# A change to a kernel

A Trainium2 kernel in raw Bass. Each change is traced through the code before it is run; then its result is given, and at the end why.

## The inputs

From the reference program:

~~~python
D_MODEL = 1024
BATCH = 1
SEQ = 256
DEPTH = 1
D_MIX = D_MODEL
N_MIXERS = 4
GROUP_W = D_MIX // N_MIXERS
HEAD_DIM = 64
N_HEADS_GROUP = GROUP_W // HEAD_DIM
QK_SCALE = HEAD_DIM ** -0.5
POOL_WINDOWS = (2, 4, 8, 16)
POOL_CH = GROUP_W // len(POOL_WINDOWS)
MAX_WINDOW = 16
RWKV_DECAY_LORA = 64
RWKV_A_LORA = 64
RWKV_GATE_LORA = 128
RWKV_COLS = 3 * GROUP_W + RWKV_DECAY_LORA + RWKV_A_LORA + RWKV_GATE_LORA
RWKV_GN_EPS = 64e-5
GLA_GATE_LORA = 16
GLA_GATE_TAU = 16.0
GLA_COLS = 4 * GROUP_W + GLA_GATE_LORA
CHUNK = 64
D_IN = GROUP_W + 4 * GROUP_W + RWKV_COLS + GLA_COLS
D_FF = 2816
NORM_EPS = 1e-6
GATE_FLOOR = 1e-30
DEPTH_2 = 2
N_A = DEPTH_2 // 2
N_B = DEPTH_2 - N_A
LRU_WIDTH = D_MODEL
LRU_BLOCKS = 4
LRU_BW = LRU_WIDTH // LRU_BLOCKS
CONV_W = 4
LRU_C = 8.0
N_HEADS = 16
D_ATTN = N_HEADS * HEAD_DIM
Q_BLOCK = 128
EPS = 1e-6
_drawn_inputs = setup_inputs
def setup_inputs(seed=0):
    out = dict(first_inputs(seed))
    for name, value in second_inputs(seed + 1).items():
        if name != "x":
            out[name + "_2"] = value
    return out
def setup_inputs(seed=0):
    import zlib
    import numpy as np
    out = dict(_drawn_inputs(seed))
    spreads = {}
    factors = {'pool_b': 8.0,
     'rwkv_k_k': 4.322,
     'rwkv_ln_b': 8.0,
     'ffn1_norm_2': 8.0,
     'mix_norm_2': 4.854,
     'a_b_r_2': 8.0,
     'a_b_i_2': 8.0,
     'kv_norm_2': 14.572,
     'k_norm_2': 25.503,
     'q_norm_2': 24.534,
     'ffn2_norm_2': 8.0,
     'a_conv_b_2': 2.989}
    for name, (base, spread) in spreads.items():
        noise = np.random.default_rng([zlib.crc32(name.encode()), seed]).standard_normal(out[name].shape)
        drawn = base * np.exp(spread * noise) if base else spread * noise
        out[name] = __import__('jax').numpy.asarray(drawn.astype(out[name].dtype))
    for name, factor in factors.items():
        out[name] = (out[name] * factor).astype(out[name].dtype)
    return out
~~~

## The kernel

This version passes the check below. Parts that the changes do not touch are left out, as marked.

~~~python
import concourse.bass as bass
from concourse import mybir
from contextlib import ExitStack
import math
F32 = mybir.dt.float32
F32R = mybir.dt.float32r
U32 = mybir.dt.uint32
ALU = mybir.AluOpType
ACT = mybir.ActivationFunctionType
P = 128
SEQ = 256
D = 1024
KD = D // P
# ... lines 14 to 17 left out
HD = 64
QK_SCALE = HD ** -0.5
NORM_EPS = 1e-6
# ... lines 21 to 23 left out
CHUNK = 64
# ... lines 25 to 27 left out
RING = 6
VERSIONS = 10
# ... lines 30 to 36 stand in the diff
HALF = D // 2
NEAR = HALF // P
PAIR = 2 * P
# ... lines 40 to 45 left out
GROUPS = [(0, 1, 2, 3), (4, 5, 6, 7), (8, 9, 10, 11), (12, 13, 14, 15), (16, 17, 18, 19), (20, 21)]
# ... lines 47 to 61 left out
RAW_ROWS = {"lru_out": 4, "attn_out": 2}
def plan_blocks():
    first, stored, kinds, at = {}, {}, [], 0
    def add(phase, names, in_hbm=None):
        nonlocal at
        first[phase], stored[phase] = len(kinds), at
# ... lines 68 to 80 left out
    add("q_in", ["split_in"] * 8)
    add("attn_out", ["rows"] * RAW_ROWS["attn_out"] + ["split_out"] * (8 - RAW_ROWS["attn_out"]))
# ... lines 83 to 89 stand in the diff
Y_SPLIT = [sum(KINDS[n] != "rows" for n in range(FIRST[phase], LAST[phase])) for phase in ("mix_out", "lru_out", "attn_out")]
Y_BEFORE = {"mix_out": 0, "lru_out": Y_SPLIT[0], "attn_out": Y_SPLIT[0] + Y_SPLIT[1]}
UPDATES_BEFORE = {"ffn_a": 0, "ffn_b": 2, "ffn_c": 4, "ffn_d": 6, "ffn_e": 7, "ffn_f": 9}
CONST_WIDTHS = [
    ("g_ffn_a", KD), ("g_mix", KD), ("g_ffn_b", KD), ("g_ffn_c", KD), ("g_lru", KD), ("g_ffn_d", KD),
# ... lines 95 to 105 left out
    at, out = 0, {}
# ... lines 107 to 133 left out
def slot(n):
    return n % RING
# ... lines 136 to 140 left out
    return HALF if KINDS[n] in ("near", "far_short") else BLK
# ... lines 142 to 150 left out
class Chain:
    def __init__(self, engine, sem):
        self.engine, self.sem, self.count = engine, sem, 0
    def __call__(self, ins):
        ins.then_inc(self.sem, 1)
        self.count += 1
        self.engine.wait_ge(self.sem, self.count)
def build(nc, x_in, blocks, consts, out):
    ctx = ExitStack()
    with ctx:
        def sb(name, shape, dt=F32):
            return ctx.enter_context(nc.sbuf_tensor(name, shape, dt))
        def sem(name):
            return ctx.enter_context(nc.semaphore(name))
        raw = sb("raw", [P, RING, BLK])
        splits_at = nc.sbuf_base
        w_hi = sb("w_hi", [P, RING, BLK], F32R)
        w_lo = sb("w_lo", [P, RING, BLK], F32R)
# ... lines 169 to 180 left out
        rstd = sb("rstd", [P, SEQ])
        rms = sb("rms", [P, SEQ])
        rstd_col = sb("rstd_col", [P, TB])
        table = sb("table", [1, 8])
# ... lines 185 to 188 left out
        ps = ctx.enter_context(nc.psum_tensor("ps", [P, 8, 512], F32))
# ... lines 190 to 198 left out
        def const(name, i=None, width=1):
            at, w = CONST_AT[name]
            if i is None:
                return cst[:, at:at + w]
            return cst[:, at + i * width:at + (i + 1) * width]
        arrived = [sem(f"arrived{s}") for s in range(RING)]
        hi_ready = [sem(f"hi_ready{s}") for s in range(RING)]
        lo_ready = [sem(f"lo_ready{s}") for s in range(RING)]
# ... lines 207 to 212 stand in the diff
        acc_done = sem("acc_done")
        sq_ready = sem("sq_ready")
        sum_ready = sem("sum_ready")
        total_ready = sem("total_ready")
        rms_ready = sem("rms_ready")
        first_rstd_ready = sem("first_rstd_ready")
        scaled_ready = sem("scaled_ready")
        rstd_ready = sem("rstd_ready")
        xn_hi_ready = sem("xn_hi_ready")
        xn_lo_ready = sem("xn_lo_ready")
        xs_ready = sem("xs_ready")
        low_taken = sem("low_taken")
        halves_added = sem("halves_added")
# ... lines 226 to 232 stand in the diff
        pool_chain = sem("pool_chain")
        gained_squares = arena[:, 13004:13004 + TB * D].rearrange("p (a b) -> p a b", a=4)
# ... lines 235 to 240 stand in the diff
            return gain_both[:, k:k + 1] if name == "both" else const(name, k)
        def pair_of_x(a):
            return x[:, 2 * a:2 * a + 2, :].rearrange("p k t -> p (k t)")
        def carve(at, *shape, of=None):
# ... lines 245 to 247 left out
            piece = (arena if of is None else of)[:, at:at + size]
# ... lines 249 to 286 left out
        lb = sb("lb", [P, 8])
# ... lines 288 to 303 left out
        state = [None] + [carve(4104 + 128 * i, 2, HD, of=in_splits) for i in range(3)]
        state_dec = carve(4104 + 384, 2, HD, of=in_splits)
        o_r, dev, t_r = (carve(512 * i, 2, SEQ) for i in range(3))
# ... lines 307 to 313 stand in the diff
            "rw_lv rw_lv_out rw_wt rw_wt_out rw_ut rw_ut_out rw_u rw_u_out rw_st rw_st_out rw_o rw_o_out rw_mean rw_dev "
            "rw_var rw_gn_root").split()}
        def need(engine, name, value):
            engine.wait_ge(ev[name], value)
# ... lines 318 to 326 left out
        sp = sb("sp", [P, 4, KD])
# ... lines 328 to 337 left out
        weights = [carve(7954 + 768 * i, 6, P) for i in range(2)]
        weights_t = [carve(9490 + 768 * i, 6, P) for i in range(2)]
# ... lines 340 to 346 stand in the diff
        @block.sync
        def _(sp):
            sp.dma_start(cst[:, 0:FIRST_CONSTS], consts[:, 0:FIRST_CONSTS]).then_inc(gains_loaded, 16)
# ... lines 350 to 356 stand in the diff
                before = n - RING
                if is_split(before):
                    sp.wait_ge(lo_ready[slot(n)], nth_split(before))
                else:
                    sp.wait_ge(used[slot(n)], nth(before))
# ... lines 362 to 368 left out
                if KINDS[n] == "near":
                    c = NFC - 1 if at == NEAR_LAST else (at - 2 * LEAD) // 3 if at < near_block(FFN_STEPS) else at - near_block(FFN_STEPS) + FFN_STEPS
                    sp.dma_start(raw[:, slot(n), 0:HALF], blocks[h0 + stored_down(c), :, 0:HALF])\
                        .then_inc(arrived[slot(n)], 16)
                elif KINDS[n].startswith("far"):
# ... lines 374 to 376 left out
                    cols = slice(HALF + PAIR * (i // len(GROUPS)), HALF + PAIR * (i // len(GROUPS) + 1))
                    sp.dma_start(raw[:, slot(n), 0:PAIR * len(group)].rearrange("p (o m) -> p o m", m=PAIR),
                                 blocks[start:stop:(3 if len(group) == 4 else 1), :, cols].rearrange("o p m -> p o m"))\
# ... lines 380 to 385 stand in the diff
            for a in range(4):
                sp.wait_ge(x_ready, 4 * (VERSIONS - 1) + a + 1)
                sp.dma_start(out[:, 2 * a:2 * a + 2, :], x[:, 2 * a:2 * a + 2, :]).then_inc(stored, 16)
            sp.wait_ge(stored, 16 * 4)
        @block.gpsimd
        def _(pool):
# ... lines 392 to 397 stand in the diff
                ins.then_inc(lo_ready[slot(n)], 1)
            chain = Chain(pool, pool_chain)
            def mixer_tables():
                pool.wait_ge(const_loaded, 16)
                pool.wait_ge(rstd_ready, 2)
                nc.gpsimd.tensor_scalar(go_on[:, :, :], const("scan_one").rearrange("p (a b) -> p a b", b=CHUNK + 1), -1.0, 1.0,
                                        ALU.mult, ALU.add).then_inc(ev["folds"], 1)
# ... lines 405 to 411 left out
                ins.then_inc(ev["folds"], 1)
                for k in range(2):
                    nc.gpsimd.memset(k_dec[k][:, :, :], 0.0)
                for k in range(2):
                    nc.gpsimd.memset(decay_from[k][:, :, :], 1.0)
                    nc.gpsimd.memset(scores[k][:, :, :], 0.0).then_inc(ev["folds"], 1)
            def pooling():
# ... lines 419 to 430 left out
                ins.then_inc(ev["pool_ready"], 1)
                need(pool, "pool_ready", 1)
            for phase in ORDER:
# ... lines 434 to 437 left out
                if phase in ("lru_in", "lru_mid"):
                    for n in range(n0, LAST[phase]):
                        if is_split(n):
                            lo(n)
                if phase in ("kv", "q_in"):
                    for n in range(n0, LAST[phase]):
# ... lines 444 to 449 stand in the diff
                    for c in range(LEAD, NFC):
                        lo(n0 + gate_block(c))
                        if not up_on_vector(c):
                            lo(n0 + gate_block(c) + 1)
# ... lines 454 to 457 left out
        def _(act):
            chain = Chain(act, act_chain)
            state = {"next": 0, "norms": 0, "taken": 0}
            end = NRING
            def hi(n):
                act.wait_ge(arrived[slot(n)], 16 * nth(n))
                if n >= RING and is_split(n - RING):
                    act.wait_ge(used[slot(n)], nth(n) - 1)
                cols = slice(0, columns_of(n))
                nc.scalar.activation(w_hi[:, slot(n), cols], raw[:, slot(n), cols], ACT.Copy)\
                    .then_inc(hi_ready[slot(n)], 1)
            def hi_until(n):
                while state["next"] <= min(n, end - 1):
                    if is_split(state["next"]):
                        hi(state["next"])
                    state["next"] += 1
            def preload(func):
                chain(nc.scalar.activation(table[:, 0:4], table[:, 4:8], func))
            def norm(version, gains, then=ACT.Silu, after=None, late=(), behind=None):
# ... lines 477 to 496 left out
                preload(ACT.Sqrt)
                if behind:
                    hi_until(behind)
                state["norms"] += 1
# ... lines 501 to 512 stand in the diff
            def first_norm():
                def square(a):
                    nc.scalar.activation(squares(a, "g_ffn_a"), pair_of_x(a), ACT.Square).then_inc(sq_ready, 1)
# ... lines 516 to 527 stand in the diff
                hi_until(5)
                act.wait_ge(total_ready, state["norms"])
                nc.scalar.activation(rms[:, :], ps[:, 3, 0:SEQ], ACT.Sqrt, scale=1.0 / D, bias=const("norm_eps"))\
                    .then_inc(rms_ready, 1)
# ... lines 532 to 540 left out
            def take_low(f, n0, c):
                tile_up, b = n0 + gate_block(c) + 1, 4 + 2 * (c % 2)
                act.wait_ge(used[slot(tile_up)], nth(tile_up))
                nc.scalar.activation(low_part[:, :, :], ps[:, b:b + 2, SEQ:], ACT.Copy).then_inc(low_taken, 1)
# ... lines 545 to 555 left out
            def mixer_one():
                def in_place(taken, ap, func):
                    need(act, "proj_out", taken)
                    nc.scalar.activation(ap, ap, func).then_inc(ev["fn_done"], 1)
                def inverse_root(out_ap, src, features, eps, name):
                    chain(nc.scalar.activation(out_ap, src, ACT.Ln, scale=1.0 / features, bias=eps))
                    nc.scalar.activation(out_ap, out_ap, ACT.Exp, scale=-0.5).then_inc(ev[name], 1)
                def tokens(i, dst, b):
                    need(act, "rw_tok", i)
                    nc.scalar.activation(dst[:, :, :], bank(b), ACT.Copy).then_inc(ev["rw_tok_out"], 1)
# ... lines 566 to 574 left out
                for c in range(2):
                    ins = nc.scalar.activation(rate[:, 4 * c:4 * c + 4, 1:],
                                               bank(4)[:, c, :].rearrange("p (a b) -> p a b", b=CHUNK), ACT.Sigmoid, bias=const("w0", c))
# ... lines 578 to 584 stand in the diff
                nc.scalar.activation(flat(inv_cum).rearrange("p (a b) -> p a b", b=CHUNK), total_rate[:, :, 1:], ACT.Exp, scale=kappa)\
                    .then_inc(ev["rw_inv"], 1)
                need(act, "rw_kk_max", 1)
                chain(nc.scalar.activation(sq[:, :, :], sq[:, :, :], ACT.Ln))
                nc.scalar.activation(sq[:, :, :], sq[:, :, :], ACT.Exp, scale=-0.5).then_inc(ev["rw_kk_rn"], 1)
# ... lines 590 to 593 left out
                nc.scalar.activation(gate_abs[:, :, :], gate_abs[:, :, :], ACT.Ln, bias=1.0).then_inc(ev["gla_ln"], 1)
# ... lines 595 to 597 left out
                nc.scalar.activation(lv[:, :, :], bank(3), ACT.Copy).then_inc(ev["rw_lv_out"], 1)
# ... lines 599 to 602 left out
                nc.scalar.activation(v_rows[0][:, :, :], bank(2), ACT.Copy).then_inc(ev["vt_out"], 1)
# ... lines 604 to 615 left out
                nc.scalar.activation(u[:, :, :], bank(5), ACT.Copy, scale=-1.0).then_inc(ev["rw_ut_out"], 1)
# ... lines 617 to 619 left out
                nc.scalar.activation(v_rows[1][:, :, :], bank(2), ACT.Copy).then_inc(ev["vt_out"], 1)
                in_place(27, hgrn_in["gate"][:, :, :], ACT.Sigmoid)
                need(act, "rw_o", 1)
                nc.scalar.activation(o_r[:, :, :], bank(4), ACT.Copy).then_inc(ev["rw_o_out"], 1)
# ... lines 624 to 628 left out
            def lru():
# ... lines 630 to 654 left out
                def root(half):
                    fours = slice(4 * half, 4 * half + 4)
                    need(act, "lru_m", half + 1)
                    nc.scalar.activation(lru_t[:, fours, :], lru_t[:, fours, :], ACT.Sqrt).then_inc(ev["lru_root"], 1)
                def gelu(half):
                    need(act, "lru_z", half + 1)
                    fours = slice(4 * half, 4 * half + 4)
                    nc.scalar.activation(gelu_z[:, fours, :], gelu_z[:, fours, :], ACT.Sigmoid,
                                         scale=2 * math.sqrt(2 / math.pi)).then_inc(ev["lru_gelu"], 1)
                need(act, "lru_abs", 1)
                chain(nc.scalar.activation(sp[:, 1, :], sp[:, 0, :], ACT.Exp, scale=-1.0))
                nc.scalar.activation(sp[:, 1, :], sp[:, 1, :], ACT.Ln, bias=1.0).then_inc(ev["lru_ln"], 1)
# ... lines 667 to 698 left out
            def y_high(phase, tiles, i, made):
                need(act, made, i + 1)
                nc.scalar.activation(xn[:, i, 0, :], tiles[:, i, :], ACT.Copy).then_inc(ev["y_hi"], 1)
# ... lines 702 to 705 left out
            def heads_root(k, a):
                need(act, "heads_n", 4 * (k - 1) + a + 1)
                nc.scalar.activation(sq_heads[a][:, :, :], bank(4 + a if k == 1 else 2 + a % 2), ACT.Sqrt, scale=1.0 / HD,
                                     bias=const("norm_eps")).then_inc(ev["heads_root"], 1)
# ... lines 710 to 727 left out
            def attention():
                out_rows = FIRST["attn_out"]
                hi_until(FIRST["q_in"] + KD - 1)
                def token_roots(first, last):
                    need(act, "q_sums", last + 1)
                    nc.scalar.activation(q_inv[:, first:last + 1, :, :, :].rearrange("p a t i j -> p (a t i j)"),
                                         ps[:, 7 if first == 3 else 2, 8 * first:8 * last + 8],
                                         ACT.Sqrt, scale=1.0 / HD, bias=const("norm_eps")).then_inc(ev["q_root"], 1)
                heads_square(2, 0)
                heads_square(2, 1)
                token_roots(0, 1)
# ... lines 739 to 745 stand in the diff
                    if c >= 2:
                        need(act, "at_w", c - 1)
                    for out_ap, scale in ((stick[c % 2][:, :, :], QK_SCALE), (pass_on[c % 2][:, :, 0:P], -QK_SCALE)):
                        ins = nc.scalar.activation(out_ap.rearrange("p (b m) s -> p b m s", b=2), z, ACT.Sigmoid, scale=scale)
                    ins.then_inc(ev["at_sig"], 1)
                def output(c):
                    need(act, "at_o", c + 1)
                    nc.scalar.activation(y[:, c, :], bank(6 + c % 2)[:, 0, :], ACT.Copy).then_inc(ev["at_y"], 1)
# ... lines 754 to 758 left out
                for c in range(KD):
# ... lines 760 to 762 left out
                    nc.scalar.activation(weights_t[c % 2][:, :, :].rearrange("p (b m) s -> p b (m s)", b=2),
                                         ps[:, 4:6, 0:3 * P], ACT.Copy).then_inc(ev["at_wt_out"], 1)
# ... lines 765 to 772 left out
                hi_until(out_rows + 5)
                output(KD - 1)
                for i in range(4, KD):
                    if i >= 6:
# ... lines 777 to 783 stand in the diff
                lambda: first_norm(),
                lambda: ffn(0, FIRST["ffn_a"]),
                lambda: (act.wait_ge(const_loaded, 16), norm(1, "g_mix", ACT.Exp, after="ffn_a"), mixer_one()),
                lambda: norm(2, "g_ffn_b", late=(0, FIRST["ffn_b"] + 3, FIRST["ffn_b"] + 4)),
# ... lines 788 to 800 left out
        def _(v):
            chain = Chain(v, dve_chain)
            x_tiles, xn_tiles, sums_done, norms, roots = [0], [0], [0], [0], [0]
            def lo(n):
                v.wait_ge(hi_ready[slot(n)], nth_split(n))
# ... lines 806 to 811 stand in the diff
                    v.wait_ge(xn_hi_ready, xn_tiles[0])
                    halves = halves_of(gains)
                    nc.vector.scalar_tensor_tensor(halves[:, k, 1, :], x[:, k, :], gain(gains, k), halves[:, k, 0, :],
                                                   ALU.mult, ALU.subtract).then_inc(xn_lo_ready, 1)
            def add_squares(a, gains):
                v.wait_ge(sq_ready, 4 * norms[0] + a + 1)
# ... lines 818 to 829 left out
            def next_x(scale, gains=None, last_block=None):
# ... lines 831 to 842 left out
                            low_halves(gains, a - 1)
                        add_squares(a - 1, gains)
# ... lines 845 to 856 stand in the diff
                if gains in FFN_OF:
                    add_halves(FFN_OF[gains], 0)
                def reciprocal(out_ap):
                    roots[0] += 1
# ... lines 861 to 877 stand in the diff
                nc.vector.tensor_tensor(gate_up[:, :, :], ps[:, b:b + 2, 0:SEQ], low_part[:, :, :], ALU.add)\
# ... lines 879 to 902 left out
            def end_ffn(n0, scale, gains):
# ... lines 904 to 933 left out
                prepare(3)
# ... lines 935 to 940 stand in the diff
                ins.then_inc(x_ready, 1)
                x_tiles[0] += 1
                v.wait_ge(x_ready, x_tiles[0])
            def signal(ins, name):
                ins.then_inc(ev[name], 1)
                sent[name] = sent.get(name, 0) + 1
                v.wait_ge(ev[name], sent[name])
# ... lines 948 to 961 left out
                signal(make(y[:, tile, :]), "y_ready")
# ... lines 963 to 1005 left out
            def mixer_one():
# ... lines 1007 to 1016 left out
                chain(nc.vector.memset(rate[:, :, 0:1], 0.0))
# ... lines 1018 to 1024 stand in the diff
                        chain(tt(state_dec[:, :, :], state[q - 1][:, :, :], by, ALU.mult))
                    need(v, "rw_st", q)
# ... lines 1027 to 1239 left out
                signal(tt(xn[:, i, 1, :], tiles[:, i, :], xn[:, i, 0, :], ALU.subtract), "y_lo")
# ... lines 1241 to 1317 left out
            def heads_finish(k, a, dst, by):
                need(v, "heads_root", 4 * (k - 1) + a + 1)
                both = slice(2 * a, 2 * a + 2)
# ... lines 1321 to 1332 left out
                signal(nc.vector.tensor_copy(rstd_col[:, :], ps[:, 3, 0:TB]), "col_out")
# ... lines 1334 to 1338 left out
            def attention():
# ... lines 1340 to 1342 left out
                    for j in range(2):
                        chain(nc.vector.memset(buf[:, 3 * j, P:], 1.0))
# ... lines 1345 to 1351 stand in the diff
                signal(ins, "at_mask")
                lo(n0 + 5)
# ... lines 1354 to 1359 left out
                def scaled_queries(a):
                    need(v, "heads_n", 4 + a + 1)
                    both = slice(2 * a, 2 * a + 2)
# ... lines 1363 to 1390 left out
                lo(FIRST["attn_out"] + 5)
                for i in range(4, KD):
# ... lines 1393 to 1400 stand in the diff
                next_x(scale, gains, LAST[phase] - 1)
            def whole_ffn(f, phase, gains, meanwhile=None):
                ffn(f, FIRST[phase], meanwhile)
                assert x_tiles[0] == 4 * UPDATES_BEFORE[phase]
# ... lines 1405 to 1421 left out
        def _(pe):
            pe.wait_ge(ones_ready, 1)
# ... lines 1424 to 1426 left out
            def three_products(where, hi, lo, both, opens, closes):
                high = both[:, 0, :]
                if not closes:
                    nc.tensor.matmul(where, hi, both.rearrange("p a t -> p (a t)"), start=opens, stop=False)
                ins = nc.tensor.matmul(where[:, 0:SEQ], lo, high, start=False, stop=False)
# ... lines 1432 to 1443 stand in the diff
                        if k == KD - 1:
                            ins.then_inc(used[slot(n)], 1)
                    if between and k == between[0]:
                        between[1]()
            def head_tiles(tiles, halves, after_norm=None, between=None):
                for k in range(KD):
                    if after_norm is not None:
                        pe.wait_ge(xn_lo_ready, KD * SPLIT_NORMS.index(after_norm) + k + 1)
                    for n, where in tiles:
                        if k == 0:
                            pe.wait_ge(lo_ready[slot(n)], nth_split(n))
# ... lines 1455 to 1462 left out
            def direct_tiles(tiles, after_norm=None, between=None):
                for k in range(KD):
                    if after_norm is not None:
                        pe.wait_ge(xs_ready, KD * DIRECT_GAINS.index(after_norm) + k + 1)
                    for n, where in tiles:
                        if k == 0:
                            pe.wait_ge(arrived[slot(n)], 16 * nth(n))
                        ins = nc.tensor.matmul(where, raw[:, slot(n), k * P:k * P + P], xs[:, k, :],
                                               start=k == 0, stop=k == KD - 1)
                        if k == KD - 1:
                            ins.then_inc(used[slot(n)], 1)
                    if between and k == between[0]:
                        between[1]()
            norms = [0]
            def total_squares(both=False):
                norms[0] += 1
                pe.wait_ge(sum_ready, norms[0])
# ... lines 1480 to 1484 left out
                ins.then_inc(total_ready, 1)
            def near_products(n0, c):
                n = n0 + near_block(c)
                pe.wait_ge(lo_ready[slot(n)], nth_split(n))
# ... lines 1489 to 1492 left out
            def far_products(n0, i):
                n, pair_no = n0 + far_block(i), i // len(GROUPS)
                group = GROUPS[i % len(GROUPS)]
                pe.wait_ge(lo_ready[slot(n)], nth_split(n))
# ... lines 1497 to 1502 left out
            def add_direct(n, rhs, start=False, stop=False, outputs=range(KD)):
                pe.wait_ge(arrived[slot(n)], 16 * nth(n))
# ... lines 1505 to 1512 left out
            def output_rows(phase, i):
                n, split = FIRST[phase] + i, Y_BEFORE[phase] + i - RAW_ROWS[phase] + 1
                pe.wait_ge(hi_ready[slot(n)], nth_split(n))
                need(pe, "y_hi", split)
                for which in (((0, 1, 2),) if i == KD - 1 else ((0,), (1,), (2,))):
                    if 1 in which:
                        need(pe, "y_lo", split)
                    if 2 in which:
                        pe.wait_ge(lo_ready[slot(n)], nth_split(n))
# ... lines 1522 to 1529 left out
            def rows_tile(n, halves, start=False, stop=False):
                pe.wait_ge(lo_ready[slot(n)], nth_split(n))
# ... lines 1532 to 1540 left out
            def ffn(f, phase, total=total_squares):
                n0 = FIRST[phase]
                def bank_of(c):
                    return 4 + 2 * (c % 2)
                def gate_up(c):
                    if c >= 2:
                        pe.wait_ge(halves_added, NFC * f + c - 1)
                    feature_tiles([(n0 + gate_block(c), bank_of(c))])
                    feature_tiles([(n0 + gate_block(c) + 1, bank_of(c) + 1)])
                def down(c):
                    pe.wait_ge(h_ready, NFC * f + c + 1)
# ... lines 1552 to 1561 stand in the diff
                elif norm == "g_ffn_e":
                    for n, b in ((n0, bank_of(0)), (n0 + 1, bank_of(0) + 1), (n0 + 2, bank_of(1))):
                        feature_tiles([(n, b)], after_norm=norm)
                    total()
# ... lines 1566 to 1572 stand in the diff
                    gate_up(k + LEAD)
                down(NFC - 3)
# ... lines 1575 to 1577 left out
                for i in range(1, N_FAR):
                    if i == len(GROUPS):
                        pe.wait_ge(x_ready, 4 * UPDATES_BEFORE[phase] + 1)
                    far_products(n0, i)
                pe.wait_ge(x_ready, 4 * UPDATES_BEFORE[phase] + 3)
# ... lines 1583 to 1625 left out
            def attend_norm(k, per_head):
# ... lines 1627 to 1632 left out
                ins.then_inc(ev["on_done"], 1)
            def projections(n0, norm, total, spare):
                before = taken[0]
                taken[0] += total
                together = 2 if norm == "g_lru" else 4
                todo = iter(range(together, total))
                def products(tiles, **when):
                    if norm in DIRECT_GAINS:
                        direct_tiles(tiles, **when)
# ... lines 1642 to 1648 stand in the diff
                        if tile_before(i, spare):
                            need(pe, "proj_out", before + tile_before(i, spare))
                        if tile_bank(i, spare) == 3:
                            pe.wait_ge(rstd_ready, norms[0])
# ... lines 1653 to 1662 left out
            def mixer_one():
# ... lines 1664 to 1696 left out
                def new_state(q):
# ... lines 1698 to 1703 left out
                    for c in range(2):
                        for opens, lhs, rhs in ((True, b_tok, u), (False, k_tok, v_tok)):
                            for j in range(2):
                                cols = slice(c * P + HD * j, c * P + HD * j + HD)
# ... lines 1708 to 1710 left out
                def of_state(q):
                    t, own = q // 2, slice(CHUNK * (q % 2), CHUNK * (q % 2) + CHUNK)
                    need(pe, "rw_st_out", q)
                    for c in range(2):
                        for j in range(2):
# ... lines 1716 to 1722 stand in the diff
                for c in range(2):
                    ins = mm(bank(3)[:, c, :], const("w2a2")[64:128, c * P:c * P + P], rw[64:128, 6, :], start=True, stop=True)
# ... lines 1725 to 1821 left out
                ins.then_inc(ev["pool_done"], 1)
# ... lines 1823 to 1850 left out
                for closes, lhs, rhs in ((False, u, mrb_t), (True, v_tok, mrk_t)):
                    for t in range(TB):
                        for c in range(2):
                            for e in range(2):
                                for j in range(2):
                                    own, cols = slice(CHUNK * e, CHUNK * e + CHUNK), slice(c * P + HD * j, c * P + HD * j + HD)
# ... lines 1857 to 1875 left out
            def lru():
                before = taken[0]
                projections(FIRST["lru_in"], "g_lru", KD, LRU_SPARE)(KD - 2)
                def gates(b):
                    n = lru_gates_block(b)
                    need(pe, "lru_xc", 2 * b + 2)
                    pe.wait_ge(arrived[slot(n)], 16 * nth(n))
# ... lines 1883 to 1915 left out
            def shared_kv():
# ... lines 1917 to 1920 left out
                pe.wait_ge(rstd_ready, norms[0])
                for t in range(TB):
                    ins = mm(ps[:, 3, t:t + 1], rstd[0:1, t * P:t * P + P], const("all_ones")[0:1, 0:1], start=True, stop=True)
                ins.then_inc(ev["col_done"], 1)
# ... lines 1925 to 1932 left out
            def attention():
# ... lines 1934 to 1956 left out
                def logits(c):
# ... lines 1958 to 1974 left out
                def weighted_values(c):
# ... lines 1976 to 1988 left out
                    ins.then_inc(ev["at_o"], 1)
# ... lines 1990 to 2053 left out
def lay_out(inp):
    import numpy as np
    def features(w, cols=None):
# ... lines 2057 to 2078 left out
    blocks = np.concatenate([
# ... lines 2080 to 2087 left out
        at, w = CONST_AT[name]
# ... lines 2089 to 2150 left out
~~~

## The check

Each version is built for the chip and then run in the instruction-level simulator with its race detector on. The run must end, and the outputs must be finite and agree with the reference within bounds. A version can fail by a data race, a semaphore race, a deadlock, NaN or inf, wrong values, a read of memory that it has not written, or a refusal by the build. The simulator fills memory that was never written with NaN and refuses most reads of bytes that still belong to an earlier tile.

## Change 1, to the kernel above

~~~diff
--- before.py
+++ after.py
@@ -30,7 +30,7 @@
 BLK = 1024
 PIECE = 256
 LEAD = 3
-UNUSED_PRODUCTS = 11
+UNUSED_PRODUCTS = 9
 FFN_STEPS = NFC - LEAD
 EARLY_SUMS = (0, 1, 2, 3, 5)
 FFN_OF = {"g_ffn_a": 0, "g_ffn_b": 1, "g_ffn_d": 3, "g_ffn_f": 5}
@@ -83,7 +83,7 @@
     add("ffn_f", ffn_kinds(), 3 * NFC)
     return first, stored, kinds, at
 FIRST, STORED, KINDS, NBLK = plan_blocks()
-DVE_SPLITS = (1, 3)
+DVE_SPLITS = (0, 1, 2, 3, 5)
 NRING = len(KINDS)
 ORDER = list(FIRST)
 LAST = dict(zip(ORDER, list(FIRST.values())[1:] + [NRING]))
@@ -207,6 +207,9 @@
         used = [sem(f"used{s}") for s in range(RING)]
         x_loaded = [sem(f"x_loaded{a}") for a in range(4)]
         gains_loaded = sem("gains_loaded")
+        half_loaded = sem("half_loaded")
+        half_hi = sem("half_hi")
+        half_lo = sem("half_lo")
         const_loaded = sem("const_loaded")
         stored = sem("stored")
         x_ready = sem("x_ready")
@@ -226,7 +229,6 @@
         gate_ready = sem("gate_ready")
         gs_ready = sem("gs_ready")
         h_ready = sem("h_ready")
-        table_ready = sem("table_ready")
         ones_ready = sem("ones_ready")
         dve_chain = sem("dve_chain")
         act_chain = sem("act_chain")
@@ -235,6 +237,7 @@
         gained_sum = arena[:, 15052:15052 + 512]
         first_rstd, scaled = arena[:, 15564:15564 + SEQ], arena[:, 15820:15820 + SEQ]
         gain_both = sb("gain_both", [P, KD])
+        eps_squared = sb("eps_squared", [P, 1])
         def halves_of(gains):
             return kv_in if gains == "g_kv" else xn
         def gain(name, k):
@@ -307,7 +310,7 @@
         rms_r = decay_to[0]
         ev = {name: sem(name) for name in (
             "proj_out gla_z gla_abs gla_ln gla_min gla_decay vt_done vt_out gla_qk sc_done sc_out o_done o_sq "
-            "on_done on_root y_ready y_made y_hi y_lo lb_zero lb_exp fn_done pool_ready pool_done folds "
+            "on_done on_root y_ready y_made y_hi y_lo lb_exp fn_done pool_ready pool_done folds "
             "qk_made qk_done qk_out far_out "
             "rw_mixed rw_lora_in rw_lora rw_iclr rw_rate rw_scan rw_cum rw_inv rw_g rw_kk_sq rw_kk_n rw_kk_max rw_kk_rn "
             "rw_dec rw_v rw_bonus_in rw_bonus rw_bonus_out rw_tok rw_tok_out rw_mat rw_mat_out rw_y rw_ym rw_z rw_z_out "
@@ -340,7 +343,7 @@
         mask_ident, mask_twice = kv_in[:, 0, 0, 0:P], kv_in[:, 1, 0, 0:2 * P]
         for name in ("lru_abs lru_ln lru_xc lru_sq lru_z lru_gelu lru_gates_done lru_ri lru_sp lru_a lru_m lru_root "
                      "heads_sq heads_n heads_root heads_ready q_sums q_root q_inv v_out at_z at_mask at_sig at_w at_wt "
-                     "at_wt_out at_o at_y at_sep col_done col_out").split():
+                     "at_wt_out at_o at_y col_done col_out").split():
             ev[name] = sem(name)
         TAKEN_BEFORE = {"mix_in": 0, "lru_in": 27, "kv": 27 + 2 * KD, "q_in": 27 + 3 * KD}
         block = ctx.enter_context(nc.Block())
@@ -350,7 +353,9 @@
             sp.dma_start(raw[:, 0, :], blocks[0, :, :]).then_inc(arrived[0], 16)
             for a in range(4):
                 sp.dma_start(x[:, 2 * a:2 * a + 2, :], x_in[:, 2 * a:2 * a + 2, :]).then_inc(x_loaded[a], 16)
-            for n in range(1, RING):
+            sp.dma_start(raw[:, 1, 0:HALF], blocks[1, :, 0:HALF]).then_inc(half_loaded, 16)
+            sp.dma_start(raw[:, 1, HALF:], blocks[1, :, HALF:]).then_inc(arrived[1], 16)
+            for n in range(2, RING):
                 sp.dma_start(raw[:, n, :], blocks[n, :, :]).then_inc(arrived[n], 16)
             sp.dma_start(cst[:, FIRST_CONSTS:], consts[:, FIRST_CONSTS:]).then_inc(const_loaded, 16)
             def load(n, phase):
@@ -380,6 +385,7 @@
                         .then_inc(arrived[slot(n)], 16)
                 else:
                     sp.dma_start(raw[:, slot(n), :], blocks[h0 + at, :, :]).then_inc(arrived[slot(n)], 16)
+            sp.wait_ge(half_lo, 1)
             for phase in ORDER:
                 for n in range(max(FIRST[phase], RING), LAST[phase]):
                     load(n, phase)
@@ -392,6 +398,12 @@
             def lo(n):
                 pool.wait_ge(hi_ready[slot(n)], nth_split(n))
                 for at in range(0, columns_of(n), PIECE):
+                    piece = slice(at, at + PIECE)
+                    ins = nc.gpsimd.tensor_tensor(w_lo[:, slot(n), piece], raw[:, slot(n), piece], w_hi[:, slot(n), piece],
+                                                  ALU.subtract)
+                ins.then_inc(lo_ready[slot(n)], 1)
+            def low_pieces(n, first):
+                for at in range(first, BLK, PIECE):
                     piece = slice(at, at + PIECE)
                     ins = nc.gpsimd.tensor_tensor(w_lo[:, slot(n), piece], raw[:, slot(n), piece], w_hi[:, slot(n), piece],
                                                   ALU.subtract)
@@ -444,6 +456,9 @@
                         if not heads_on_vector(n - n0):
                             lo(n)
                 if phase.startswith("ffn"):
+                    if phase == "ffn_a":
+                        pool.wait_ge(hi_ready[slot(n0)], 1)
+                        low_pieces(n0, HALF)
                     for n in range(n0, n0 + 2 * LEAD):
                         if n not in DVE_SPLITS:
                             lo(n)
@@ -501,12 +516,14 @@
                 if gains in FFN_OF:
                     take_low(FFN_OF[gains], FIRST["ffn_" + "abcdef"[FFN_OF[gains]]], 0)
                 act.wait_ge(total_ready, state["norms"])
-                nc.scalar.activation(rms[:, :], ps[:, 3, 0:SEQ], ACT.Sqrt, scale=1.0 / D, bias=const("norm_eps"))\
-                    .then_inc(rms_ready, 1)
                 if gains == "both":
+                    act.wait_ge(scaled_ready, 1)
+                    nc.scalar.activation(rms[:, :], scaled, ACT.Sqrt, scale=1.0 / D, bias=eps_squared[:, :]).then_inc(rms_ready, 1)
+                    nc.scalar.activation(first_rstd, ps[:, 3, 0:SEQ], ACT.Sqrt, scale=1.0 / D, bias=const("norm_eps"))\
+                        .then_inc(first_rstd_ready, 1)
                     take_low(2, FIRST["ffn_c"], 0)
-                    act.wait_ge(scaled_ready, 1)
-                    nc.scalar.activation(rms[:, :], scaled, ACT.Sqrt, scale=1.0 / D, bias=const("norm_eps"))\
+                else:
+                    nc.scalar.activation(rms[:, :], ps[:, 3, 0:SEQ], ACT.Sqrt, scale=1.0 / D, bias=const("norm_eps"))\
                         .then_inc(rms_ready, 1)
                 if then:
                     preload(then)
@@ -516,12 +533,14 @@
                 for a in range(4):
                     act.wait_ge(x_loaded[a], 16)
                     high_halves("g_ffn_a", a)
-                hi_until(2)
-                square(0)
-                square(1)
+                act.wait_ge(half_loaded, 16)
+                nc.scalar.activation(w_hi[:, 1, 0:HALF], raw[:, 1, 0:HALF], ACT.Copy).then_inc(half_hi, 1)
+                act.wait_ge(arrived[1], 16)
+                nc.scalar.activation(w_hi[:, 1, HALF:], raw[:, 1, HALF:], ACT.Copy).then_inc(hi_ready[1], 1)
+                state["next"] = 2
                 hi_until(3)
-                square(2)
-                square(3)
+                for a in range(4):
+                    square(a)
                 hi_until(4)
                 state["norms"] += 1
                 take_low(0, FIRST["ffn_a"], 0)
@@ -578,7 +597,6 @@
                 ins.then_inc(ev["rw_rate"], 1)
                 need(act, "rw_lora", 3)
                 nc.scalar.activation(g_r[:, :, :], bank(5), ACT.Copy).then_inc(ev["rw_g"], 1)
-                need(act, "lb_zero", 1)
                 nc.scalar.activation(lb[:, 2:4], lb[:, 0:2], ACT.Exp).then_inc(ev["lb_exp"], 1)
                 need(act, "rw_scan", 1)
                 nc.scalar.activation(cum[:, :, :], total_rate[:, :, :], ACT.Exp, scale=-kappa).then_inc(ev["rw_cum"], 1)
@@ -739,7 +757,7 @@
                 heads_square(2, 2)
                 token_roots(2, 2)
                 preload(ACT.Sigmoid)
-                need(act, "at_sep", 1)
+                need(act, "at_mask", 1)
                 def sigmoids(c):
                     need(act, "at_z", c + 1)
                     z = ps[:, 2 * (c % 2):2 * (c % 2) + 2, 0:3 * P].rearrange("p b (m s) -> p b m s", m=3)
@@ -777,7 +795,7 @@
                         hi_until(out_rows + i)
                     y_high("attn_out", y, i, "at_y")
                 hi_until(FIRST["ffn_f"] + 2)
-            act.wait_ge(table_ready, 1)
+            act.wait_ge(ones_ready, 1)
             preload(ACT.Sqrt)
             hi_until(0)
             steps = [
@@ -806,6 +824,8 @@
                 cols = slice(0, columns_of(n))
                 nc.vector.tensor_tensor(w_lo[:, slot(n), cols], raw[:, slot(n), cols], w_hi[:, slot(n), cols],
                                         ALU.subtract).then_inc(lo_ready[slot(n)], 1)
+            def low_half(n, cols):
+                return nc.vector.tensor_tensor(w_lo[:, n, cols], raw[:, n, cols], w_hi[:, n, cols], ALU.subtract)
             def low_halves(gains, a):
                 for k in (2 * a, 2 * a + 1):
                     xn_tiles[0] += 1
@@ -845,12 +865,19 @@
                 sums_done[0] += 1
                 inverse_root(gains)
             def first_x(gains):
+                v.wait_ge(hi_ready[0], 1)
+                low_half(0, slice(0, HALF)).then_inc(half_lo, 1)
                 for a in range(4):
                     low_halves(gains, a)
-                lo(DVE_SPLITS[0])
-                lo(DVE_SPLITS[1])
+                v.wait_ge(half_hi, 1)
+                low_half(1, slice(0, HALF)).then_inc(half_lo, 1)
+                v.wait_ge(hi_ready[1], 1)
+                low_half(1, slice(HALF, BLK)).then_inc(lo_ready[1], 1)
+                lo(2)
+                lo(3)
                 for a in range(4):
                     add_squares(a, gains)
+                lo(5)
                 inverse_root(gains)
             def inverse_root(gains):
                 norms[0] += 1
@@ -861,17 +888,14 @@
                     v.wait_ge(rms_ready, roots[0])
                     return nc.vector.reciprocal(out_ap, rms[:, :])
                 if gains == "both":
-                    reciprocal(first_rstd).then_inc(first_rstd_ready, 1)
-                    v.wait_ge(first_rstd_ready, 1)
-                    chain(nc.vector.tensor_tensor(scaled, ps[:, 3, SEQ:], first_rstd, ALU.mult))
-                    nc.vector.tensor_tensor(scaled, scaled, first_rstd, ALU.mult).then_inc(scaled_ready, 1)
+                    v.wait_ge(total_ready, norms[0])
+                    chain(nc.vector.tensor_copy(scaled, ps[:, 3, 0:SEQ]))
+                    nc.vector.scalar_tensor_tensor(scaled, scaled, NORM_EPS, ps[:, 3, SEQ:], ALU.mult, ALU.add)\
+                        .then_inc(scaled_ready, 1)
+                reciprocal(rstd[:, :]).then_inc(rstd_ready, 1)
+                v.wait_ge(rstd_ready, norms[0])
+                if gains == "both":
                     add_halves(2, 0)
-                    chain(reciprocal(rstd[:, :]))
-                    ins = nc.vector.tensor_tensor(rstd[:, :], rstd[:, :], first_rstd, ALU.mult)
-                else:
-                    ins = reciprocal(rstd[:, :])
-                ins.then_inc(rstd_ready, 1)
-                v.wait_ge(rstd_ready, norms[0])
             def add_halves(f, c):
                 b = 4 + 2 * (c % 2)
                 v.wait_ge(low_taken, NFC * f + c + 1)
@@ -935,6 +959,9 @@
                 if gains:
                     inverse_root(gains)
             def gain_x(a):
+                if a == 0:
+                    v.wait_ge(first_rstd_ready, 1)
+                    chain(nc.vector.reciprocal(first_rstd, first_rstd))
                 for k in (2 * a, 2 * a + 1):
                     ins = nc.vector.scalar_tensor_tensor(x[:, k, :], x[:, k, :], const("g_final", k), first_rstd,
                                                          ALU.mult, ALU.mult)
@@ -1018,7 +1045,7 @@
                 for buf in (pool_in, win_a, win_b):
                     chain(nc.vector.memset(buf[:, :, 0:PAD], 0.0))
                 logits = const("lb_logits")
-                signal(tt(lb[:, 0:2], logits, logits, ALU.subtract), "lb_zero")
+                chain(tt(lb[:, 0:2], logits, logits, ALU.subtract))
                 def next_state(q):
                     if q > 1:
                         by = last_dec[:, :].rearrange("p (c q) -> p c q", q=NCH)[:, :, q - 1:q].broadcast_to([P, 2, HD])
@@ -1345,7 +1372,7 @@
                 chain(nc.vector.memset(row_end[:, :, :], 0.0))
                 for j in range(2):
                     ins = nc.vector.memset(row_end[:, 3 * j + 1:3 * j + 3, P:], 1.0)
-                signal(ins, "at_sep")
+                chain(ins)
                 nc.vector.tensor_copy(mask_ident, const("ident"))
                 for m in range(2):
                     ins = nc.vector.tensor_copy(mask_twice[:, m * P:m * P + P], const("not_before"))
@@ -1393,8 +1420,9 @@
                     if i >= 6:
                         lo(FIRST["attn_out"] + i)
                     y_low("attn_out", y, i)
-            nc.vector.memset(table[:, :], 1.0).then_inc(table_ready, 1)
+            nc.vector.memset(table[:, :], 1.0)
             nc.vector.memset(low_part[:, :, :], 1.0).then_inc(ones_ready, 1)
+            chain(nc.vector.memset(eps_squared[:, :], NORM_EPS * NORM_EPS))
             v.wait_ge(gains_loaded, 16)
             nc.vector.tensor_tensor(gain_both[:, :], const("g_final"), const("g_ffn_c"), ALU.mult)
             def end_sublayer(scale, phase, gains):
@@ -1432,12 +1460,14 @@
                 if closes:
                     ins = nc.tensor.matmul(where, hi, both.rearrange("p a t -> p (a t)"), start=False, stop=True)
                 return ins
-            def feature_tiles(tiles, after_norm=None, between=None):
+            def feature_tiles(tiles, after_norm=None, between=None, in_halves=False):
                 for k in range(KD):
                     if after_norm is not None:
                         pe.wait_ge(xn_lo_ready, KD * SPLIT_NORMS.index(after_norm) + k + 1)
                     for n, b in tiles:
-                        if k == 0:
+                        if k == 0 and in_halves:
+                            pe.wait_ge(half_lo, n + 1)
+                        elif k == (KD // 2 if in_halves else 0):
                             pe.wait_ge(lo_ready[slot(n)], nth_split(n))
                         wh, wl = (w[:, slot(n), k * P:k * P + P] for w in (w_hi, w_lo))
                         ins = three_products(ps[:, b, :], wh, wl, xn[:, k, :, :], k == 0, k == KD - 1)
@@ -1552,10 +1582,9 @@
                     near_products(n0, c)
                 norm = ("g_ffn_a", "g_ffn_b", "both", "g_ffn_d", "g_ffn_e", "g_ffn_f")[f]
                 if f == 0:
-                    feature_tiles([(n0, bank_of(0))], after_norm=norm)
-                    feature_tiles([(n0 + 1, bank_of(0) + 1)])
+                    feature_tiles([(n0, bank_of(0))], after_norm=norm, in_halves=True)
+                    feature_tiles([(n0 + 1, bank_of(0) + 1)], in_halves=True)
                     feature_tiles([(n0 + 2, bank_of(1))])
-                    total()
                 elif norm == "both":
                     feature_tiles([(n0, bank_of(0)), (n0 + 1, bank_of(0) + 1), (n0 + 2, bank_of(1))], after_norm=norm,
                                   between=(6, total))
@@ -1566,7 +1595,7 @@
                 else:
                     feature_tiles([(n0, bank_of(0)), (n0 + 1, bank_of(0) + 1), (n0 + 2, bank_of(1))], after_norm=norm)
                     total()
-                feature_tiles([(n0 + 3, bank_of(1) + 1)])
+                feature_tiles([(n0 + 3, bank_of(1) + 1)], between=(1, total) if f == 0 else None)
                 gate_up(2)
                 for k in range(FFN_STEPS):
                     down(k)
@@ -1642,7 +1671,7 @@
                     else:
                         head_tiles(tiles, kv_in if norm == "g_kv" else xn, **when)
                 products([(n0 + i, ps[:, 4 + i, 0:SEQ]) for i in range(together)], after_norm=norm,
-                         between=(2 if together == 4 else KD - 2, total_squares))
+                         between=(3 if together == 4 else KD - 2, total_squares))
                 def tile(count=1):
                     for _ in range(count):
                         i = next(todo)
@@ -1716,7 +1745,7 @@
                             head = slice(HD * j, HD * j + HD)
                             ins = mm(ps[own, 4 + j, c * HD:c * HD + HD], w_t[head, c, q * CHUNK:(q + 1) * CHUNK], state[q][head, c, :], start=True, stop=True)
                     ins.then_inc(ev["rw_u"], 1)
-                direct_tiles([(n0, ps[:, 6, 0:SEQ]), (n0 + 1, ps[:, 7, 0:SEQ])], after_norm="g_mix", between=(3, total_squares))
+                direct_tiles([(n0, ps[:, 6, 0:SEQ]), (n0 + 1, ps[:, 7, 0:SEQ])], after_norm="g_mix", between=(4, total_squares))
                 tile(2)
                 need(pe, "rw_lora_in", 1)
                 pe.wait_ge(rstd_ready, norms[0])
~~~

### Trace

1. The hunks in order.
 - `UNUSED_PRODUCTS` goes from 11 to 9, and `DVE_SPLITS` from (1, 3) to (0, 1, 2, 3, 5).
 - New semaphores `half_loaded`, `half_hi`, `half_lo`; `table_ready` is removed; new SBUF tensor `eps_squared` [P, 1].
 - `lb_zero` and `at_sep` leave the event lists.
 - SP loads block 1 in two DMAs and waits `half_lo` >= 1 before the ring loads.
 - Pool gains `low_pieces`, used for block 0 from HALF.
 - ACT: the "both" norm takes one root of `scaled`, then writes `first_rstd` from bank 3. `first_norm` splits block 1 in halves and squares after `hi_until(3)`. The `lb_zero` wait goes, `at_sep` becomes `at_mask`, and `table_ready` becomes `ones_ready`.
 - DVE: `low_half`, a new `first_x`, a new "both" branch in `inverse_root`, a reciprocal in `gain_x`, and the memset changes.
 - PE: `in_halves`, `total` for f == 0 moves into block 3, and two `between` indices move by one.

2. Block 0 in slot 0. ACT runs `hi_until(0)`, so `hi_ready[0]` = 1. DVE waits for it, writes `w_lo[:, 0, 0:512]` and raises `half_lo` to 1. Pool waits for the same value, writes pieces 512 and 768, and raises `lo_ready[0]` to 1. Then `n not in DVE_SPLITS` over 0..5 leaves only `lo(4)` to Pool. DVE has 0 (half), 1, 2, 3 and 5. Each block's `lo_ready` is incremented exactly once: 0 by Pool, 1 by DVE's second half, 2, 3 and 5 by DVE, 4 by Pool.

3. Can block 6 overwrite raw slot 0 while DVE still reads its first half? The load waits `lo_ready[0]`, which is Pool's alone. The new `sp.wait_ge(half_lo, 1)` covers DVE's read, since the first `half_lo` increment is on that instruction. Closed. The rewrite of `w_hi` and `w_lo` in slot 0 comes after `used[0]`, which PE raises at k = 7.

4. Block 1. DMA 1 raises `half_loaded` to 16 and DMA 2 raises `arrived[1]` to 16, on separate semaphores. ACT waits each before its own half, raising `half_hi` to 1 and `hi_ready[1]` to 1. `state["next"] = 2` prevents a repeat. DVE waits `half_hi`, writes half one (`half_lo` = 2), waits `hi_ready[1]`, and writes half two (`lo_ready[1]` = 1). Block 7's load waits `lo_ready[1]` >= 1; DVE is strict FIFO, and its first-half read also precedes that increment. The later count on `arrived[1]` is 32, as `16 * nth(n)` expects.

5. PE with `in_halves`. For n = 0, k = 0 waits `half_lo` >= 1 and k = 4 waits `lo_ready[0]` >= 1. For n = 1 the values are `half_lo` >= 2 and `lo_ready[1]` >= 1. Columns for k = 0..3 are 0:512, exactly HALF. `w_hi` is covered because each lo writer waited for the matching hi. With `in_halves` false the `elif` compares k with 0, the old behaviour. Only DVE increments `half_lo`, in order, so neither the SP nor the PE threshold is ambiguous.

6. Does the start deadlock?
 - ACT: hi 0, high halves, hi 1 in halves, hi 2, hi 3, squares 0..3, hi 4, `take_low(0, ..., 0)` waiting `used[1]` >= 1, `hi_until(5)`, then `total_ready`.
 - DVE: half 0, low halves, block 1, `lo(2)`, `lo(3)`, four `add_squares`, `lo(5)`, then `inverse_root`.
 - For `used[1]` PE's `feature_tiles` calls wait only for `half_lo` 2, `lo_ready[0..1]` and the xn lows, none of which waits for hi 5. PE then takes blocks 2 and 3 and, after k = 1 of block 3, the total. `lo(5)` waits on ACT, which waits on `used[1]`, which does not wait on `lo(5)`. No cycle.
 - The total writes bank 3 while tile 3 accumulates in bank 7 (`bank_of(1) + 1`), so its start flag clears another bank's bits.

7. "both" arithmetic. Old: f = 1/sqrt(S1/D + eps), r = f/sqrt(S2 f²/D + eps). That equals 1/sqrt(S2/D + eps(S1/D + eps)) = 1/sqrt((S2 + eps S1)/D + eps²). New: `scaled` = S1 * `NORM_EPS` + S2, with scale 1/D and bias `eps_squared` = 1e-12. They are equal.

8. "both" operands and ordering. The copy reads bank 3 and is chained. The `scalar_tensor_tensor` has one PSUM tensor and one SBUF tensor, within the Trainium skill's PSUM limit of one PSUM tensor input. DVE first waits `total_ready`. Does ACT touch bank 3 at the same time? That would be a collision by the same page, two reads included. ACT waits `scaled_ready` >= 1, on DVE's last bank 3 read, before reading `ps[:, 3, 0:SEQ]`. DVE next waits `rms_ready` and uses SBUF, then `add_halves` on banks 4 and 5, after `low_taken`. Closed.

9. Can PE's later products reach bank 3 while ACT reads it for `first_rstd`? PE's `down(0)` waits `h_ready`, which follows `add_halves(2, 0)`. That waits `low_taken`, which ACT raises after the `first_rstd` read on its FIFO. Ordered. The `rms_ready` count falls by one on both sides, since the "both" branch calls `reciprocal` once and ACT increments once.

10. `add_halves(2, 0)` now comes last, so the `rstd_ready` wait no longer stands between it and DVE's next read of `gate_up`. Is that read protected? The lines after `ALU.add)\` and the per-chunk body are left out. Chunks c >= 1 have no `inverse_root` wait behind them either, so a wait must belong to the chunk path, but whether c = 0 shares it is not printed. This stays the residual risk.

11. `gain_x(0)` waits `first_rstd_ready` >= 1 (one ACT increment), inverts in place under `chain`, then multiplies. The callers are left out; calls must begin with a = 0. `first_rstd` spans 15564..15820, `scaled` starts at 15820, and `gained_squares` ends at 13004 + 2048 = 15052 if TB is 2. No overlap appears.

12. `eps_squared` is memset under `chain` before any norm, and ACT reads it after `scaled_ready` from the same DVE queue. `table` is memset before `low_part`; `ones_ready` is on the later instruction of the FIFO engine, so ACT's `table` read is ordered.

13. `lb_zero` is gone. ACT's `Exp` on `lb[:, 0:2]` follows `need(act, "rw_lora", 3)`. Those PE products read `rw` slices or tiles made from them, all derived from projections, and DVE writes `lb` in its mixer set-up. The exact DVE increment behind `rw_lora_in` is left out, but data flow puts it behind DVE's projection work, later than the chained `lb` write.

14. `at_sep` becomes `at_mask`: on DVE the mask copies follow the separator memsets with no wait between except the chain, and the signal precedes `lo(n0 + 5)`. The new wait is later and cannot form a cycle.

15. The `between` moves: direct tiles now require `xs_ready` for k = 4 before the total, instead of k = 3. The `projections` path already places g_lru's total after k = 6. For the four-tile case, k = 3 precedes the total, while other FFN norms total after k = 7. The producers of `xs` for g_mix are left out, but nothing printed makes them wait for the total.

16. Weighing. No printed line gives a race, cycle or wrong value. The riskiest new access is ACT's bank 3 read for `first_rstd`, closed by `act.wait_ge(scaled_ready, 1)` ahead and `low_taken` behind. The unseen wait after `add_halves(2, 0)` is the main doubt, with the hidden `xs` and `rw_lora_in` producers next. The forecast is that the version passes.

Verdict before the run: it passes the check (chance of passing: 82 in 100).

### Result

The version passed the check. It also gave the right result on a Trainium2 chip.

## Why change 1 passed

A near version failed with a data race:

~~~text
RaceCondition: Single-core race (core 0)
WRITE(raw) without proper synchronization with prior op READ(raw) which is DVE instruction #5, but this WRITE is only synchronized with DVE instructions through #2. The current op is SDMA packets on HWDGE queue of SP (qSPDynamicHW) engines 0,1,2,3,4,5,6,7,8,9,10,11,12,13,14,15 (#13 on engine 0).
Prior Instruction I-5185 : DVE TensorTensor wait:S[hi_ready0]>=1 out=[dt.float32r@w_lo_set:[[6144, 128], [1, 512]]] in=[dt.float32@raw_set:[[6144, 128], [1, 512]], dt.float32r@w_hi_set:[[6144, 128], [1, 512]]] op=AluOpType.subtract  update:S[half_lo]++1
[cut]
~~~

From that version to this one:

~~~diff
--- before.py
+++ after.py
@@ -386,4 +386,5 @@
                 else:
                     sp.dma_start(raw[:, slot(n), :], blocks[h0 + at, :, :]).then_inc(arrived[slot(n)], 16)
+            sp.wait_ge(half_lo, 1)
             for phase in ORDER:
                 for n in range(max(FIRST[phase], RING), LAST[phase]):
~~~

The easiest place to break is the first reload of raw slot 0. Block 0's low part is now made by two engines: DVE's `low_half(0, slice(0, HALF))` raises `half_lo`, and Pool's `low_pieces(n0, HALF)` alone raises `lo_ready[0]`. The ring load waits only `sp.wait_ge(lo_ready[slot(n)], nth_split(before))`, which says nothing about DVE's read of columns 0 to 511. The added `sp.wait_ge(half_lo, 1)` orders that read before every ring load.

The near version lacks exactly this line. Its message names a WRITE to `raw` by the SP queue against DVE instruction #5, which reads 512 elements of `raw` from the start of a 6144-element row, waits `hi_ready0` and updates `half_lo`. That is the block 0 half. The write is likely the load of block 6, the first reload of slot 0; the message does not name the block. The rule, from the message, is that a DMA write must be synchronized with a compute engine's earlier read of the same bytes.

Slot 1 needs no such wait, by the code: DVE itself raises `lo_ready[1]` on the second half, behind its own first-half read. In bank 3, ACT's read for `first_rstd` stands behind `act.wait_ge(scaled_ready, 1)`, after DVE's last read of that bank.

The trace in hindsight. Step 3 decided it: it asked whether block 6 could overwrite slot 0 and closed that with `sp.wait_ge(half_lo, 1)`, the line the near version lacks. Step 15 is false in "other FFN norms total after k = 7": the "both" norm has `between=(6, total)`, so its total comes after k = 6, and `g_ffn_a` now has it after k = 1 of block 3. Steps 10, 11, 13 and 15 rested on left-out lines: the wait after `add_halves(2, 0)`, the callers of `gain_x`, the increments of `rw_lora_in` and the producers of `xs`. The simulator pass settles those doubts for its race and deadlock checks; the chip run separately gave the right result.

To carry over. When the work on one buffer slot is split between two engines and only one raises the semaphore that frees the slot, without having waited for the other, check that the reloading DMA also waits for the other engine's last read.
